# A change to a kernel

A Trainium2 kernel in raw Bass. Each change is traced through the code before it is run; then its result is given, and at the end why.

## The inputs

From the reference program:

~~~python
D_MODEL = 1024
BATCH = 1
SEQ = 512
DEPTH = 1
HEAD_DIM = 64
SB_HEADS = 8
SB_WIDTH = SB_HEADS * HEAD_DIM
RW_HEADS = 8
RW_WIDTH = RW_HEADS * HEAD_DIM
DECAY_LORA = 64
ICLR_LORA = 64
GATE_LORA = 160
N_BRANCHES = 2
SHIFT_WIDTH = 3 * RW_WIDTH + DECAY_LORA + ICLR_LORA + GATE_LORA
IN_COLS = 3 * SB_WIDTH + SHIFT_WIDTH + N_BRANCHES * D_MODEL
N_GROUPS = 4
EXPERTS_PER_GROUP = 8
N_EXPERTS = N_GROUPS * EXPERTS_PER_GROUP
TOP_K_IN_GROUP = 2
D_EXPERT = 512
Q_BLOCK = 128
NORM_EPS = 1e-6
GN_EPS = 64e-5
L2_EPS = 1e-12
kernel_name = 'hybrid_stickbreak_rwkv7_hmoe_block'
_drawn_inputs = setup_inputs
def setup_inputs(seed: int = 0) -> dict:
    key = jax.random.key(seed)
    ks = jax.random.split(key, 32)
    f32 = jnp.float32
    L = DEPTH
    def nrm(k, shape, scale):
        return jax.random.normal(k, shape, f32) * scale
    return {
        'x': nrm(ks[0], (BATCH, SEQ, D_MODEL), 1.0),
        'c': nrm(ks[1], (BATCH, D_MODEL), 1.0),
        'w_mod': nrm(ks[2], (L, D_MODEL, 6 * D_MODEL), 0.5 * D_MODEL ** -0.5),
        'b_mod': nrm(ks[3], (L, 6 * D_MODEL), 0.01),
        'norm_gains': 1.0 + nrm(ks[4], (L, 4, D_MODEL), 0.02),
        'w_in': nrm(ks[5], (L, D_MODEL, IN_COLS), D_MODEL ** -0.5),
        'gate_bias': nrm(ks[6], (L, N_BRANCHES * D_MODEL), 0.01),
        'shift_mu': jax.random.uniform(ks[7], (L, SHIFT_WIDTH), f32),
        'w0': nrm(ks[8], (L, RW_WIDTH), 0.5),
        'w_decay_up': nrm(ks[9], (L, DECAY_LORA, RW_WIDTH), 0.5 * DECAY_LORA ** -0.5),
        'a0': nrm(ks[10], (L, RW_WIDTH), 0.1),
        'w_iclr_up': nrm(ks[11], (L, ICLR_LORA, RW_WIDTH), ICLR_LORA ** -0.5),
        'w_gate_up': nrm(ks[12], (L, GATE_LORA, RW_WIDTH), GATE_LORA ** -0.5),
        'k_k': 0.85 + nrm(ks[13], (L, RW_WIDTH), 0.05),
        'k_a': 1.0 + nrm(ks[14], (L, RW_WIDTH), 0.05),
        'r_k': nrm(ks[15], (L, RW_HEADS, HEAD_DIM), 0.1),
        'lnx_w': 1.0 + nrm(ks[16], (L, RW_WIDTH), 0.02),
        'lnx_b': nrm(ks[17], (L, RW_WIDTH), 0.01),
        'w_o_sb': nrm(ks[18], (L, SB_WIDTH, D_MODEL), SB_WIDTH ** -0.5),
        'w_o_rw': nrm(ks[19], (L, RW_WIDTH, D_MODEL), RW_WIDTH ** -0.5),
        'w_out': nrm(ks[20], (L, D_MODEL, D_MODEL), D_MODEL ** -0.5),
        'w_group': nrm(ks[21], (L, D_MODEL, N_GROUPS), D_MODEL ** -0.5),
        'w_router': nrm(ks[22], (L, D_MODEL, N_EXPERTS), D_MODEL ** -0.5),
        'w_up1': nrm(ks[23], (L, N_EXPERTS, D_MODEL, D_EXPERT), D_MODEL ** -0.5),
        'w_up3': nrm(ks[24], (L, N_EXPERTS, D_MODEL, D_EXPERT), D_MODEL ** -0.5),
        'w_down': nrm(ks[25], (L, N_EXPERTS, D_EXPERT, D_MODEL), D_EXPERT ** -0.5),
    }
def setup_inputs(seed=0):
    import zlib
    import numpy as np
    out = dict(_drawn_inputs(seed))
    spreads = {}
    factors = {'gate_bias': 7.372, 'k_k': 4.407, 'lnx_w': 3.122, 'lnx_b': 8.0}
    for name, (base, spread) in spreads.items():
        noise = np.random.default_rng([zlib.crc32(name.encode()), seed]).standard_normal(out[name].shape)
        drawn = base * np.exp(spread * noise) if base else spread * noise
        out[name] = __import__('jax').numpy.asarray(drawn.astype(out[name].dtype))
    for name, factor in factors.items():
        out[name] = (out[name] * factor).astype(out[name].dtype)
    return out
~~~

## The kernel

This version passes the check below. Parts that the changes do not touch are left out, as marked.

~~~python
from contextlib import ExitStack
import numpy as np
import concourse.bass as bass
from concourse import mybir
F32 = mybir.dt.float32
F32R = mybir.dt.float32r
I32 = mybir.dt.int32
ALU = mybir.AluOpType
ACT = mybir.ActivationFunctionType
AX = mybir.AxisListType.X
P = 128
T = 512
D = 1024
KD = D // P
NT = T // P
# ... lines 16 to 24 left out
CAP = 64
NSET = 3
# ... lines 27 to 41 left out
_widths = [("ident", 128), ("ones", 128), ("eps", 4), ("ntri", 128), ("nones", 128), ("blk", 128), ("before", 128),
# ... lines 43 to 62 left out
def constants():
# ... lines 64 to 71 left out
    put("nones", -np.ones((P, P)))
    put("ones", np.ones((P, P)))
# ... lines 74 to 85 left out
    put("m64", np.broadcast_to(CAP * np.arange(8)[None, :], (P, 8)))
    put("blk18", np.broadcast_to(LOOPED + np.arange(MAXO)[None, :], (P, MAXO)))
    put("dest", np.concatenate([p + P * np.arange(4)[None, :] + T * ch - NOWHERE for ch in range(2)], 1))
    put("slot", p % CAP + CAP * np.array([[0, 1, 2, LAST, LAST + 1]]))
    put("eps", np.broadcast_to(np.array([[1e-6, 64e-5, 1.0, 0.0]]), (P, 4)))
    return m
def build(nc, x, c, w_mod, b_mod, gains, w_in, gate_bias, shift_mu, w0, w_decay_up, a0, w_iclr_up, w_gate_up,
# ... lines 93 to 95 left out
    with ctx:
# ... lines 97 to 105 left out
        with (nc.sbuf_tensor("results", [P, D], F32R) as yo, nc.sbuf_tensor("key_rows", [P, 2, T], F32) as key_rows,
              nc.sbuf_tensor("key_diagonals", [P, 2, NT, P], F32) as key_diag):
            pass
        h_lo_first = sb("h_lower_first", [P, 6, T], F32R)
        with (nc.sbuf_tensor("w_upper", [P, 3, KD, P], F32R) as w_hi, nc.sbuf_tensor("h_lower_last", [P, 2, T], F32R) as h_lo_last,
              nc.sbuf_tensor("w_lower1", [P, 4096], F32R) as w_lo1, nc.sbuf_tensor("w_lower2", [P, 4096], F32R) as w_lo2,
              nc.sbuf_tensor("between0", [P, 6 * 2048], F32), nc.sbuf_tensor("wo1_lower", [P, KD, T], F32R) as wo1_lower,
              nc.sbuf_tensor("between1", [P, 7 * 2048], F32), nc.sbuf_tensor("h_upper", [P, KD, T], F32R) as h_hi):
            pass
        with nc.sbuf_tensor("m_lower", [P, KD, T], F32R) as m_lower:
            pass
        with (nc.sbuf_tensor("over0", [P, 4096], F32), nc.sbuf_tensor("wo0_lower", [P, KD, 512], F32R) as wo0_lower,
              nc.sbuf_tensor("over1", [P, 4096 + 1024], F32), nc.sbuf_tensor("m_upper0", [P, 2, 512], F32R) as m_upper0,
              nc.sbuf_tensor("beside_rows", [P, 2048], F32), nc.sbuf_tensor("m_upper2", [P, 4, 512], F32R) as m_upper2,
              nc.sbuf_tensor("over2", [P, 6 * 2048], F32), nc.sbuf_tensor("wo0_upper0", [P, 4, 512], F32R) as wo0_upper0,
              nc.sbuf_tensor("over3", [P, 2048], F32), nc.sbuf_tensor("wo0_upper1", [P, 4, 512], F32R) as wo0_upper1,
              nc.sbuf_tensor("over4", [P, 2048], F32), nc.sbuf_tensor("m_upper1", [P, 2, 512], F32R) as m_upper1,
              nc.sbuf_tensor("over5", [P, 3072], F32), nc.sbuf_tensor("wo1_upper", [P, KD, 512], F32R) as wo1_upper):
            pass
        with (nc.sbuf_tensor("on0", [P, 3 * 4096 + 2048], F32), nc.sbuf_tensor("orw_upper0", [P, 2, D], F32R) as orw_upper0,
              nc.sbuf_tensor("on1", [P, 6 * 2048], F32), nc.sbuf_tensor("orw_upper1", [P, 2, D], F32R) as orw_upper1,
              nc.sbuf_tensor("on2", [P, 2048], F32), nc.sbuf_tensor("y_lower", [P, FT, T], F32R) as y_lo,
              nc.sbuf_tensor("on3", [P, 3 * 2048], F32), nc.sbuf_tensor("orw_lower1", [P, 2, D], F32R) as orw_lower1):
            pass
        ring = sb("ring", [P, 3, 4096])
        with nc.sbuf_tensor("under_gates", [P, 2 * 2048], F32), nc.sbuf_tensor("gate_upper", [P, 2, KD, P], F32R) as gate_hi:
            pass
        with nc.sbuf_tensor("below", [P, 10 * 2048], F32), nc.sbuf_tensor("sp_parts", [P, 4, ZW], F32R) as sp_parts:
            pass
        with nc.sbuf_tensor("under_back", [P, 12 * 2048 + 512], F32), nc.sbuf_tensor("back", [P, NSET, T], F32R) as back:
            pass
        arena = sb("arena", [P, 17, 2048])
# ... lines 138 to 140 left out
        with nc.sbuf_tensor("h_lower_kept", [P, 2, T], F32R) as h_kept:
# ... lines 142 to 150 left out
        idx_i = sb("idx_i", [CAP, MAXB], I32)
        idx_now = sb("idx_now", [CAP, NSET], I32)
        nblk_i = sb("nblk_i", [1, 24], I32)
        ps = ctx.enter_context(nc.psum_tensor("ps", [P, 8, 512], F32))
        psf = ps[:, :, :].rearrange("p b n -> p (b n)")
        def K(name):
            a, w = CONST[name]
            return cst[:, a:a + w]
# ... lines 159 to 161 left out
        def S(i, n=1):
# ... lines 163 to 165 left out
        eps_rms, eps_gn, one = K("eps")[:, 0:1], K("eps")[:, 1:2], K("eps")[:, 2:3]
# ... lines 167 to 178 left out
        AR = S(s_AR, 2).rearrange("p (f c a t) -> p f c a t", f=FT, c=NCH, a=2)
# ... lines 180 to 189 left out
        x1 = S(s_x1, 2).rearrange("p (t n) -> p t n", t=NT)
        xin, xn = x1, S(s_rows, 2).rearrange("p (t n) -> p t n", t=NT)
# ... lines 192 to 215 left out
        hrow = [S(14, 1)[0:CAP, 0:D], S(14, 1)[0:CAP, D:2 * D], S(13, 1)[0:CAP, D:2 * D]]
        hgT = S(12, 1)[:, 0:512].rearrange("p (k s) -> p k s", k=KD)
        sil, hid, hidT = (S(13, 1)[:, 256 * i:256 * i + 256] for i in range(3))
        acc = x1
# ... lines 220 to 277 left out
        mix_done, osb_evac, gr_evac, merged_ready = sem("mix_done"), sem("osb_evac"), sem("gr_evac"), sem("merged_ready")
        lacc_ready, lcol_done, lcol_evac = sem("lacc_ready"), sem("lcol_done"), sem("lcol_evac")
        modc_turned, rows_moved = sem("modc_turned"), sem("rows_moved")
# ... lines 281 to 285 left out
        logit_done, gsum_ready, oh_ready, rank_done, factor_ready, table_done, route_ready = (sem(n) for n in (
            "logit_done", "gsum_ready", "oh_ready", "rank_done", "factor_ready", "table_done", "route_ready"))
        w_in_sem = [[sem(f"expert_w{m}_in{u}") for m in range(3)] for u in range(NSET)]
        up_half = sem("up_half")
        zeroed, idx_link = sem("zeroed"), sem("idx_link")
# ... lines 291 to 293 left out
        hg_done, hg_ready, up_done, sil_ready, hid_ready, ht_done, ht_ready, down_done, yo_ready = (sem(n) for n in (
            "hg_done", "hg_ready", "up_done", "sil_ready", "hid_ready", "ht_done", "ht_ready", "down_done", "yo_ready"))
        hrow_in = [sem(f"hrow_in{u}") for u in range(NSET)]
        UP_BANK, DOWN_BANK = 2, 3
        BACK_BANK, FIN_BANK = (4, 6, 4, 6), (4, 6, 0, 2)
# ... lines 299 to 329 left out
        before = {}
# ... lines 331 to 409 left out
        def _(sp):
            sp.wait_ge(params_in, 16 * N_SMALL)
            for n, (name, src, width, sl) in enumerate(chunk_table):
# ... lines 413 to 429 left out
                if name == "WO0":
                    sp.wait_ge(sb_gated, KD)
                    sp.wait_ge(rows_moved, 16)
                    for m in range(4):
                        if m in (0, 3):
                            sp.dma_start(rows[:, 0, :] if m == 0 else row_out, mod_dram[m, :].partition_broadcast(P)).then_inc(rows_moved, 16)
                        else:
                            sp.dma_start(V(("SH1", "A1")[m - 1]), mod_dram[m, :].rearrange("(p k) -> p k", k=KD)).then_inc(rows_moved, 16)
# ... lines 438 to 441 left out
            load_expert(sp, 1, 0, 1)
            sp.wait_ge(y_done, NT)
            load_expert(sp, 1, 2, 1)
            sp.wait_ge(y_done, 2 * NT)
            load_expert(sp, 0, 0, 0)
            load_expert(sp, 0, 1, 0)
            load_expert(sp, 1, 1, 1)
            first = lambda i, m: esrc[i][:, bass.ds(2, 1), 2048 * m:2048 * m + 2048].rearrange("p a n -> p (a n)")
            first_down = dn[:, bass.ds(2, 1), :, :].rearrange("p a k n -> p (a k) n")
            sp.wait_ge(x1_ready, 2 * NT)
            for m in range(2):
                sp.dma_start(eset_up[2][0][:, 2048 * m:2048 * m + 2048], first(0, m)).then_inc(w_in_sem[2][m], 16)
# ... lines 454 to 460 stand in the diff
            with sp.Fori(0, LOOPED // NSET - 1) as it:
                for u in range(NSET):
                    sp.wait_ge(up_half, NSET * it + (u + 1))
                    load_expert(sp, u, 0, NSET * it + (NSET + u))
                    sp.wait_ge(up_done, NSET * it + (u + 1))
                    load_expert(sp, u, 1, NSET * it + (NSET + u))
                    sp.wait_ge(down_done, NSET * it + (u + 1))
                    load_expert(sp, u, 2, NSET * it + (NSET + u))
            sp.wait_ge(route_ready, 1)
            n_over = sp.value_load(nblk_i[0:1, 1:2], min_val=0, max_val=MAXO // NSET)
            with sp.If(n_over > 0):
                with sp.Fori(0, n_over) as it:
# ... lines 473 to 503 left out
        def _(pool):
# ... lines 505 to 552 left out
                output_weight_lower(1, k)
            pool.wait_ge(merged_ready, KD)
            nc.gpsimd.memset(S(14), 0.0)
            nc.gpsimd.memset(S(13)[:, D:2 * D], 0.0).then_inc(zeroed, 1)
            pool.wait_ge(zeroed, 1)
            pool.wait_ge(h2_moved, 16 * NT)
            pool.wait_ge(table_ready, 1)
            def gather_rows(u, index):
                nc.gpsimd.indirect_dma_start(
                    out=hrow[u], out_offset=None, in_=h2_dram, in_offset=bass.IndirectOffsetOnAxis(ap=index, axis=0),
                    bounds_check=T - 1, oob_is_err=False).then_inc(hrow_in[u], 16)
            for u in range(1, NSET):
                gather_rows(u, idx_i[:, u:u + 1])
# ... lines 566 to 572 stand in the diff
            nc.gpsimd.tensor_copy(w_now, w_slot[:, 0:NSET]).then_inc(w_now_ready, NSET)
            with pool.Fori(0, again) as it:
                for u in range(NSET):
                    pool.wait_ge(hg_done, NSET * it + (u + 1))
                    nc.gpsimd.tensor_copy(idx_now[:, u:u + 1], idx_i[:, bass.ds(NSET * it + (NSET + u), 1)]).then_inc(idx_link, 1)
                    pool.wait_ge(idx_link, NSET * it + (u + 1))
                    pool.sem_inc(register_pass, 1)
                    gather_rows(u, idx_now[:, u:u + 1])
                    pool.wait_ge(yo_ready, NSET * it + (u + 1))
                    nc.gpsimd.tensor_copy(w_now[:, u:u + 1], w_slot[:, bass.ds(NSET * it + (NSET + u), 1)]).then_inc(w_now_ready, 1)
            for u in range(E - LOOPED):
                pool.wait_ge(hg_done, NSET * again + (u + 1))
                pool.sem_inc(register_pass, 1)
# ... lines 586 to 591 left out
        def _(act):
# ... lines 593 to 626 left out
            def weight_upper(n):
# ... lines 628 to 631 left out
                A(upper(n), chunk(name, KD)[:, ks, cols], ACT.Copy).then_inc(w_rounded, 1)
            weight_upper(0)
            weight_upper(1)
            for k in range(KD):
# ... lines 636 to 644 left out
                A(h_hi[:, k, :], h_first[:, k, :], ACT.Copy).then_inc(h_rounded, 1)
# ... lines 646 to 654 left out
            for n in range(N_RW):
                if n >= 2:
                    act.wait_ge(shifted, n - 1)
                evac(raw[0:32 if n == 2 else P, n % 2, 1:T + 1], ACT.Copy)
# ... lines 659 to 668 left out
            for f in range(FT):
                evac(S4(s_g)[:, f, :], ACT.Copy)
# ... lines 671 to 678 left out
            for f in range(FT):
                weight_upper(N_RW + 4 + f)
                evac(S4(s_q)[:, f, :], ACT.Copy, scale=HD ** -0.5)
            for f in range(FT):
                weight_upper(N_RW + 8 + f)
                evac(S4(s_ka)[:, f, :], ACT.Copy)
            act.wait_ge(tok_src, 1)
            for t in range(NT):
                evac(S4(s_va)[:, t, :], ACT.Copy)
            for n in range(0, 3 * NCH, 2):
# ... lines 689 to 691 left out
                A(dst[0:64, cc, :, :], src[:, :, 0:64], ACT.Copy)
                A(dst[64:128, cc, :, :], src[:, :, 64:128], ACT.Copy).then_inc(tr_act, 1)
            act.wait_ge(lora_in, 16 * 5)
            A(tri_r[:, 0, :], K("ntri"), ACT.Copy)
            A(tri_r[:, 1, :], K("nones"), ACT.Copy).then_inc(lora_tri, 1)
# ... lines 697 to 705 left out
            def round_term(h):
                act.wait_ge(sp_masked, h + 1)
                A(sp_hi[h % 2], e_buf[h % 2], ACT.Copy).then_inc(sp_rounded, 1)
# ... lines 709 to 714 left out
            def values_out(p):
                act.wait_ge(av_all, 2 * p + 2)
                A(S4(s_q)[:, p, :], ps[:, 6, :], ACT.Copy).then_inc(ysb_ready, 1)
# ... lines 718 to 729 left out
            eyeb = K("eye").rearrange("p (o t) -> p o t", o=1).broadcast_to((P, FT * NCH, C))
            for place in (s_X, s_W):
                A(S(place).rearrange("p (g t) -> p g t", t=C), eyeb, ACT.Copy).then_inc(eye_copied, 1)
# ... lines 733 to 736 left out
            def w_out_of_psum(n):
# ... lines 738 to 742 left out
                A(by_parity(chk[s_W][:, n % FT]), ps[:, 0:2, 0:256].rearrange("p h (c t) -> p h c t", t=C),
                  ACT.Copy).then_inc(invw_evac, 1)
            def swap_halves(f):
                act.wait_ge(gram_evac, 3 * f + 1)
                turned = lambda i, a: by_parity(chk[i][a:a + HD, f])[:, 1 - f % 2]
                A(turned(s_XT, HD), turned(s_W, 0), ACT.Copy)
                A(turned(s_XT, 0), turned(s_W, HD), ACT.Copy).then_inc(invt_swap, 1)
            def output_evac(n):
# ... lines 751 to 753 left out
                A(osb[:, n % 2, :], ps[:, 2 + n % 2, :], ACT.Copy).then_inc(osb_evac, 1)
# ... lines 755 to 761 left out
            for n in range(5 * FT):
                w_out_of_psum(n)
                if n % FT == FT - 1:
                    output_evac(n // FT + 3)
                    if n // FT < 3:
                        at = slice(2 * (n // FT), 2 * (n // FT) + 2)
                        A(h_hi[:, at, :], hT[:, at, :], ACT.Copy)
            act.wait_ge(dve_chunk, 8)
            act.wait_ge(sb_gated, KD)
            A(h_kept[:, :, :], hT[:, 6:KD, :], ACT.Copy).then_inc(h_rounded, 1)
            def gate_upper(i):
# ... lines 773 to 778 left out
                A(hi, whole_, ACT.Copy).then_inc(w_rounded, 1)
            gate_upper(0)
            gate_upper(1)
            for b in range(4):
                act.wait_ge(hp_done, 2 * (b // 2) + 2)
                for f0 in range(2):
                    first = 4 * (b // 2) + (b + f0) % 2
                    A(tok[s_H][:, first:first + 3:2, f0::2, :],
                      ps[:, HP_BANK[b], :].rearrange("p (c f d) -> p c f d", c=2, f=FT)[:, :, f0::2, :],
                      ACT.Copy).then_inc(hp_evac, 1)
            act.wait_ge(modc_turned, 1)
            A(shift_row, ps[:, 3, P:P + NG + E], ACT.Copy)
            link(A(prow[0:32, :], ps[0:32, 3, 0:P], ACT.Copy))
            act.dma_start(mod_dram.rearrange("m (f p) -> (m f) p", p=P), prow[0:32, :]).then_inc(rows_moved, 16)
            act.wait_ge(h_split[1], KD // 2 + 1)
            A(h_hi[:, 6:KD, :], hT[:, 6:KD, :], ACT.Copy).then_inc(h_rounded, 1)
# ... lines 795 to 799 left out
            for cc in range(NCH):
# ... lines 801 to 803 left out
                A(SAs[:, cc % 2, :].rearrange("p (g b v) -> p g b v", b=2, v=HD),
                  ps[:, 4:6, 256:384].rearrange("p b (g v) -> p g b v", v=HD), ACT.Copy).then_inc(sa_evac, 1)
                act.wait_ge(yc_done, cc + 1)
                for a in (0, HD):
                    A(S4(s_y)[a:a + HD, :, C * cc:C * cc + C],
                      ps[HD - a:2 * HD - a, 7 if cc % 2 else 0, 0:256].rearrange("p (f t) -> p f t", f=FT),
                      ACT.Copy).then_inc(yc_evac, 1)
# ... lines 811 to 815 left out
            act.dma_start(x1[:, :, :], x.rearrange("o (t p) n -> p (o t) n", p=P)).then_inc(x_in, 16)
# ... lines 817 to 824 left out
            for f in range(FT):
                act.wait_ge(yrw_ready, f + 1)
                A(y_hi[f], S4(s_y)[:, f, :], ACT.Copy).then_inc(h_rounded, 1)
# ... lines 828 to 830 left out
            def output_weight_upper(half, k):
                A(wo_hi[half][k], chunk(("WO1", "WO0")[half], KD)[:, k, :], ACT.Copy).then_inc(w_rounded, 1)
            arrived(act, "WO1")
            for k in range(KD):
                output_weight_upper(0, k)
                act.wait_ge(merged_ready, k + 1)
                A(m_hi[k], merged[:, k, :], ACT.Copy).then_inc(h_rounded, 1)
# ... lines 838 to 846 left out
            for t in range(NT):
# ... lines 848 to 853 left out
                if t == NT - 1:
                    act.wait_ge(x1T_done, NT + 1)
                    A(hT[:, 0:4, P * t:P * t + P], ps[:, 2, :].rearrange("p (k t) -> p k t", k=4), ACT.Copy).then_inc(x1T_evac, 1)
                link(A(squares, x1[:, t, :], ACT.Square, accum_out=V("ss", 8 + t)))
                link(A(V("ss", 8 + t), V("ss", 8 + t), ACT.Ln, scale=1.0 / D, bias=eps_rms))
                A(V("rs", 8 + t), V("ss", 8 + t), ACT.Exp, scale=-0.5).then_inc(rstd2, 1)
                if t < NT - 1:
                    act.wait_ge(x1T_done, t + 1)
                    A(hT[:, :, P * t:P * t + P], psf[:, 1024 * (t % 2):1024 * (t % 2) + D].rearrange("p (k t) -> p k t", k=KD),
                      ACT.Copy).then_inc(x1T_evac, 1)
                act.wait_ge(rstd2, t + 1)
                if t >= 2:
                    act.wait_ge(h2_moved, 16 * t)
                link(A(h2tok[:, t % 2, :], x1[:, t, :], ACT.Copy, scale=V("rs", 8 + t)))
                act.dma_start(h2_dram[P * t:P * t + P, :], h2tok[:, t % 2, :]).then_inc(h2_moved, 16)
# ... lines 869 to 874 stand in the diff
            def expert_act(blocks, weight, loaded=None):
                act.wait_ge(up_done, blocks)
                A(sil, ps[:, UP_BANK, 0:256], ACT.Silu).then_inc(sil_ready, 1)
                if loaded is not None:
                    act.wait_ge(w_now_ready, loaded)
                act.wait_ge(down_done, blocks)
                for a, h in ((0, 0), (HD, 512)):
                    last = A(yo[a:a + HD, h:h + 512], ps[a:a + HD, DOWN_BANK, :], ACT.Copy, scale=weight[a:a + HD, :])
                last.then_inc(yo_upper, 1)
            for u in range(NSET):
                expert_act(u + 1, w_now[:, u:u + 1], NSET)
            with act.Fori(0, again) as it:
                for u in range(NSET):
# ... lines 888 to 891 left out
            def x1_scaled(t):
                A(x1_rows[t], x1_rows[t], ACT.Copy, scale=std2[:, t:t + 1]).then_inc(x1_back, 1)
# ... lines 894 to 906 left out
        def _(dve):
# ... lines 908 to 912 left out
            TT, TS, STT, CP = (nc.vector.tensor_tensor, nc.vector.tensor_scalar, nc.vector.scalar_tensor_tensor,
# ... lines 914 to 921 left out
            def mod_rows_out(j):
                dve.wait_ge(mod_done, j + 1)
                row, half = EARLY[j] // 2, EARLY[j] % 2
                CP(acc_e[:, row, 512 * half:512 * half + 512], ps[:, 5 + j % 2, :]).then_inc(acc_ready, 1)
# ... lines 926 to 949 left out
            CP(par[:, 0:NROW], ps[:, 7, P:P + NROW])
            CP(par[:, PAR["bmod"][0]:PAR["bmod"][0] + 3 * KD], ps[:, 7, 2 * P:2 * P + 3 * KD]).then_inc(par_ready, 1)
# ... lines 952 to 996 left out
            for f in range(FT):
                dve.wait_ge(pa_evac, 15 + f + 1)
                for cc in range(NCH):
                    sl = slice(C * cc, C * cc + C)
                    ins = nc.vector.tensor_tensor_scan(S4(s_cum)[:, f, sl], K("ones")[:, 0:C], S4(s_sig)[:, f, sl], 0.0,
# ... lines 1002 to 1030 left out
            link(CP(PC[:, :], P3(s_P)[:, :, C - 1]))
# ... lines 1032 to 1042 left out
            for n in range(1, 3 * NCH, 2):
# ... lines 1044 to 1046 left out
                CP(dst[0:64, cc, :, :], src[:, :, 0:64])
                CP(dst[64:128, cc, :, :], src[:, :, 64:128]).then_inc(tr_dve, 1)
# ... lines 1049 to 1062 left out
            for j in range(NH):
                dve.wait_ge(lcol_done, j + 1)
                TT(own[:, j % 4], ps[:, LATE_BANK[j], :].rearrange("p (q n) -> p q n", q=4),
                   K("ident").rearrange("p (o n) -> p o n", o=1).broadcast_to((P, 4, P)), ALU.mult).then_inc(lcol_evac, 1)
# ... lines 1067 to 1069 left out
            eyeb = K("eye").rearrange("p (o t) -> p o t", o=1).broadcast_to((P, FT * NCH, C))
            link(CP(P3(s_XT), eyeb))
            dve.wait_ge(eye_copied, 2)
            def mk(name, k=0):
                return K(name)[:, 64 * k:64 * k + 64].rearrange("p (o t) -> p o t", o=1).broadcast_to((P, NCH, C))
# ... lines 1075 to 1101 left out
            def mk4(name, k):
                return K(name)[:, 64 * k:64 * k + 64].rearrange("p (o u t) -> p o u t", o=1, u=1).broadcast_to((P, 2, NCH // 2, C))
# ... lines 1104 to 1122 left out
            for cc in range(NCH):
                if cc == 0:
                    dve.wait_ge(hp_evac, 8)
                    CP(Zs[:, :], tok[s_H][:, 0, :, :].rearrange("p f v -> p (f v)")).then_inc(zc_evac, 1)
# ... lines 1127 to 1131 left out
                if cc < NCH - 1:
                    if cc == 0:
                        dve.wait_ge(st_done, 1)
                        CP(ST[:, 1, :], ps[:, 6, 0:256]).then_inc(st_evac, 1)
# ... lines 1136 to 1166 left out
            dve.wait_ge(rows_moved, 80)
# ... lines 1168 to 1174 left out
            ident3 = K("ident").rearrange("p (o q) -> p o q", o=1)
            io = K("iota64").rearrange("p (o n) -> p o n", o=1)
# ... lines 1177 to 1207 left out
            for t in range(NT):
# ... lines 1209 to 1217 left out
                STT(x1[:, t, 512:1024], y_late[:, t, :], V("rs", 4 + t), x1[:, t, 512:1024], ALU.mult, ALU.add).then_inc(x1_ready, 1)
                STT(x1[:, t, 0:512], y, V("rs", 4 + t), x1[:, t, 0:512], ALU.mult, ALU.add).then_inc(x1_ready, 1)
            dve.wait_ge(x1T_done, NT)
            CP(hT[:, 4:KD, P * (NT - 1):P * NT], ps[:, 3, :].rearrange("p (k t) -> p k t", k=4)).then_inc(x1T_evac, 1)
# ... lines 1222 to 1225 left out
            turn = rt[:, 248:248 + 2 * NT]
            place = rt[:, 200 + 2 * NT * 5:200 + 2 * NT * 6]
            i12 = rt[:, 56:64]
            STT(turn.rearrange("p (c t) -> p c t", c=2), i_g.rearrange("p t o -> p o t").broadcast_to((P, 2, NT)), -float(EG),
# ... lines 1230 to 1236 left out
            link(TT(cmp7, cnt.rearrange("p (o e) -> p o e", o=1).broadcast_to((P, 7, E)),
                    K("m64")[:, 1:8].rearrange("p (m o) -> p m o", o=1).broadcast_to((P, 7, E)), ALU.is_gt))
            link(nc.vector.tensor_reduce(nov.rearrange("p (e o) -> p e o", o=1), cmp7.rearrange("p m e -> p e m"), AX, ALU.add))
            link(nc.vector.tensor_tensor_scan(ends, K("ones")[:, 0:E], nov, float(LOOPED), ALU.mult, ALU.add))
# ... lines 1241 to 1251 left out
            link(TT(c7, o1(rk_).broadcast_to((P, N2, 7)),
                    K("m64")[:, 1:8].rearrange("p (o m) -> p o m", o=1).broadcast_to((P, N2, 7)), ALU.is_ge))
# ... lines 1254 to 1258 left out
            link(STT(rk_, turn, 2.0, rk_, ALU.mult, ALU.add))
            link(STT(rr, q_, -float(CAP), rk_, ALU.mult, ALU.add))
            link(TS(turn, rr, float(CAP), -float(CAP), ALU.is_ge, ALU.mult))
            link(TT(rr, rr, turn, ALU.add))
            TT(R(1168, 512, N2), io[:, :, 0:CAP].broadcast_to((P, N2, CAP)), o1(rr).broadcast_to((P, N2, CAP)), ALU.is_equal)
            ohb = selb.rearrange("p c t b -> p (c t) b")
            for i in range(N2):
                TS(ohb[:, i, :], K("iota64")[:, 0:MAXB], blk_[:, i:i + 1], K("dest")[:, i:i + 1], ALU.is_equal, ALU.mult).then_inc(factor_ready, 1)
# ... lines 1267 to 1269 left out
            link(TT(R(512, 512, N2), R(1168, 512, N2), o1(in_first).broadcast_to((P, N2, CAP)), ALU.mult))
            TT(rsc[:, 1680:1936], rsc[:, 512:768], rsc[:, 768:1024], ALU.add).then_inc(factor_ready, 1)
            dve.wait_ge(table_done, 1)
            second, where = rt[:, 300:300 + MAXB], rt[:, 360:360 + MAXB]
            link(TS(where, ps[:, 3, 0:MAXB], float(NOWHERE), None, ALU.add))
            link(TS(second, where, float(T), -float(T), ALU.is_ge, ALU.mult))
            TT(idx_i[:, :], where[0:CAP], second[0:CAP], ALU.add).then_inc(table_ready, 1)
            link(STT(key, blk_, float(CAP), rr, ALU.mult, ALU.add))
            for c in range(2):
                TT(key_diag[:, c], ident3.broadcast_to((P, NT, P)), o1(key[:, NT * c:NT * c + NT]).broadcast_to((P, NT, P)),
                   ALU.mult).then_inc(factor_ready, 1)
            def rows_turned_in(count):
                dve.wait_ge(hg_done, count)
# ... lines 1283 to 1294 stand in the diff
            link(TT(lt6, K("blk18")[0:1, 0:MAXO:NSET], ends[0:1, E - 1:E].broadcast_to((1, MAXO // NSET)), ALU.is_lt))
            link(nc.vector.tensor_reduce(rt[0:1, 288:289], lt6, AX, ALU.add))
            link(CP(nblk_i[0:1, 1:2], rt[0:1, 288:289]))
            link(TS(nblk_i[0:1, 0:1], rt[0:1, 288:289], float(LOOPED // NSET), None, ALU.add))
            TS(nblk_i[0:1, 20:21], rt[0:1, 288:289], float(LOOPED // NSET - 1), None, ALU.add).then_inc(route_ready, 1)
            dve.wait_ge(gsum_ready, 1)
            gs = o1(rt[:, 64:68])
            link(nc.vector.tensor_reduce(gs, rt[:, 16:32].rearrange("p (t n) -> p t n", t=NT), AX, ALU.add))
            link(STT(rt[:, 68:72], rt[:, 36:40], 1.0, rt[:, 64:68], ALU.add, ALU.mult))
            link(nc.vector.reciprocal(routf[:, 0:4], rt[:, 68:72]))
            link(TT(routf[:, 4:8], routf[:, 0:4], rt[:, 36:40], ALU.mult))
            CP(slot_key, K("slot")[:, 0:NSET]).then_inc(back_step, 1)
            dve.wait_ge(route_ready, 1)
            again = dve.value_load(nblk_i[0:1, 20:21], min_val=LOOPED // NSET - 1, max_val=(LOOPED + MAXO) // NSET - 1)
            def add_back(t, sent):
                dve.wait_ge(back_done, sent)
                TT(two_banks(acc[:, t, :]), two_banks(acc[:, t, :]), ps[:, BACK_BANK[t]:BACK_BANK[t] + 2, :], ALU.add).then_inc(back_added, 1)
# ... lines 1312 to 1319 left out
            def back_rows(u, turn):
                b, slot = back[:, u, :], slot_key[:, u:u + 1]
                if u == 0:
                    dve.wait_ge(back_step, turn_steps * turn + 1)
                TS(b, key_rows[:, 0, :], slot, None, ALU.is_equal).then_inc(back_step, 1)
                dve.wait_ge(back_step, turn_steps * turn + (2 * u + 2))
                STT(b, key_rows[:, 1, :], slot, b.bitcast(F32), ALU.is_equal, ALU.add).then_inc(back_step, 1)
                if u == NSET - 1:
                    dve.wait_ge(back_step, turn_steps * turn + turn_steps)
                    TS(slot_key, slot_key, float(NSET * CAP), None, ALU.add).then_inc(back_step, 1)
            def expert_dve(before, rows, weight, first=False, last=False):
                if not first:
                    add_back(0, NT * before - 3)
                    add_back(1, NT * before - 2)
                rows()
                dve.wait_ge(sil_ready, before + 1)
                TT(hid, sil, ps[:, UP_BANK, 256:512], ALU.mult).then_inc(hid_ready, 1)
# ... lines 1337 to 1343 stand in the diff
                    rows_turned_in(before + 2)
                if not first:
                    add_back(2, NT * before - 1)
                    add_back(3, NT * before)
                yo_lower(before + 1, weight)
            nc.vector.reciprocal(std2, V("rs", 8, NT))
# ... lines 1350 to 1356 stand in the diff
            for u in range(NSET):
                expert_dve(u, lambda: back_rows(u, 0), w_now[:, u:u + 1], first=(u == 0))
            with dve.Fori(0, again) as it:
                for u in range(NSET):
                    expert_dve(NSET * it + (NSET + u), lambda: back_rows(u, it + 1), w_now[:, u:u + 1])
            def back_rows_last(u):
                b, slot = back[:, u, :], K("slot")[:, NSET + u:NSET + u + 1]
                link(TS(b, key_rows[:, 0, :], slot, None, ALU.is_equal))
                STT(b, key_rows[:, 1, :], slot, b.bitcast(F32), ALU.is_equal, ALU.add)
            for u in range(E - LOOPED):
                expert_dve(NSET * again + (NSET + u), lambda: back_rows_last(u), w_slot[:, LAST + u:LAST + u + 1],
                           last=(u == E - LOOPED - 1))
            row2 = row_out.rearrange("p (h n) -> p h n", h=2)
# ... lines 1370 to 1386 left out
        def _(pe):
            mm, tr = nc.tensor.matmul, nc.tensor.transpose
            ident = K("ident")
# ... lines 1390 to 1399 left out
            def mod_columns(i):
                pe.wait_ge(acc_ready, i + 1)
                row, half = EARLY[i] // 2, EARLY[i] % 2
                for k in range(4 * half, 4 * half + 4):
                    last = mm(ps[:, 7, KD * row + k:KD * row + k + 1], acc_e[:, row, P * k:P * k + P], K("ones")[:, 0:1],
                              start=True, stop=True, skip_group_check=True)
# ... lines 1406 to 1476 left out
            for f in range(FT):
# ... lines 1478 to 1481 left out
                mm(ps[:, 6 + f % 2, :], K("blk"), S4(s_kk2)[:, f, :], start=True, stop=True).then_inc(pd_done, 1)
            for n in range(N_RW + 1, len(proj_tiles)):
                project(n)
            def bonus_sums():
                pe.wait_ge(bonus_in, 1)
                for f in range(FT):
                    if f >= 2:
                        pe.wait_ge(bonus_ready, f - 1)
                    mm(ps[:, 6 + f % 2, :], K("blk"), S4(s_bonus)[:, f, :], start=True, stop=True).then_inc(pd_done, 1)
# ... lines 1491 to 1520 left out
            def scores(p):
                if p >= 1:
                    pe.wait_ge(att_ready, 2 * p)
                for j in (0, 1, 3, 2):
                    for a in (0, HD):
                        o = (1536 if a else 0) + OFF[j]
                        last = mm(psf[:, o:o + WID[j]], S4(s_ka)[a:a + HD, p, P * j:P * j + P],
                                  S4(s_q)[a:a + HD, p, P * j:T], start=(j != 3), stop=True, skip_group_check=True)
                last.then_inc(z_done, 1)
            def sums(h):
                pe.wait_ge(sp_split, h + 1)
                for j in range(NT):
                    for jj in range(j, NT):
                        o = 1536 * (h % 2) + OFF[j] + P * (jj - j)
                        for sp in (sp_hi[h % 2], sp_lo[h % 2]):
                            last = mm(psf[:, o:o + WID[jj]], tri_r[:, 0 if jj == j else 1, :],
                                      sp[:, OFF[jj]:OFF[jj] + WID[jj]], start=False, stop=True, skip_group_check=True)
                last.then_inc(cum_done, 1)
            def values(p):
                pe.wait_ge(gs_evac, 2 * p + 2)
                pe.wait_ge(att_masked, 2 * p + 2)
                for j in range(NT):
                    for a in (0, HD):
                        h = 2 * p + a // HD
                        last = mm(ps[a:a + HD, 6, P * j:T], S4(s_va)[:, j, HD * h:HD * h + HD],
                                  e_buf[h % 2][:, OFF[j]:OFF[j] + WID[j]], start=(j == 0), stop=(j == NT - 1),
                                  skip_group_check=True)
# ... lines 1548 to 1602 left out
            def late_sum(j):
# ... lines 1604 to 1606 left out
                mm(ps[:, LATE_BANK[j], :], K("ones"), acc_l[j], start=True, stop=True).then_inc(lcol_done, 1)
# ... lines 1608 to 1610 left out
            for f in range(FT):
                def products(src, o):
                    for cc in range(NCH):
                        for a in (0, HD):
                            last = mm(psf[a:a + HD, o + P * cc:o + P * cc + P], chk[src][a:a + HD, f, cc, :],
                                      AR[a:a + HD, f, cc, :, :].rearrange("p a t -> p (a t)"), start=True, stop=True,
                                      skip_group_check=True)
# ... lines 1618 to 1628 left out
                for cc in range(NCH):
                    for a in (0, HD):
                        last = mm(ps[a:a + HD, 4 + f % 2, C * cc:C * cc + C], AR[a:a + HD, f, cc, 0, :],
                                  chk[s_B][a:a + HD, f, cc, :], start=True, stop=True, skip_group_check=True)
# ... lines 1633 to 1641 left out
            def w_product(n):
# ... lines 1643 to 1647 left out
                for cc in range(NCH):
                    for a in (0, HD):
                        o = other_half(f, cc, a)
                        last = mm(ps[o:o + HD, cc % 2, C * (cc // 2):C * (cc // 2) + C], chk[s_MT][a:a + HD, f, cc, :],
                                  chk[s_X][a:a + HD, f, cc, :], start=True, stop=True, skip_group_check=True)
                last.then_inc(invw_done, 1)
            def x_product(n):
# ... lines 1655 to 1657 left out
                for cc in range(NCH):
                    for a in (0, HD):
                        i = other_half(f, cc, a)
                        last = mm(ps[a:a + HD, 4 + cc % 2, C * (cc // 2):C * (cc // 2) + C], chk[s_XT][i:i + HD, f, cc, :],
                                  chk[s_W][i:i + HD, f, cc, :], start=True, stop=True, skip_group_check=True)
                last.then_inc(invx_done, 1)
            def xt_product(n):
# ... lines 1665 to 1667 left out
                for cc in range(NCH):
                    for a in (0, HD):
                        last = mm(ps[a:a + HD, 6 + n % 2, C * cc:C * cc + C], chk[s_W][a:a + HD, f, cc, :],
                                  chk[s_XT][a:a + HD, f, cc, :], start=True, stop=True, skip_group_check=True)
# ... lines 1672 to 1688 left out
            for k in range(KD):
                last = mm(ps[:, 3, P:P + NG + E], K("ones"), shift_wr[:, k, :], start=(k == 0), stop=(k == KD - 1),
                          skip_group_check=True)
            last.then_inc(modc_turned, 1)
            for cc in range(NCH):
                at = 256 * (cc % 4 // 2)
                for f in range(FT):
                    bank = HP_BANK[2 * (cc // 4) + (f + cc) % 2]
                    for a in (0, HD):
                        q = other_half(f, cc, a)
                        last = mm(ps[q:q + HD, bank, at + HD * f:at + HD * f + HD], chk[s_Mak][a:a + HD, f, cc, :],
                                  tok[s_Vt][a:a + HD, cc, f, :], start=True, stop=True, skip_group_check=True)
# ... lines 1701 to 1703 left out
            for cc in range(NCH):
# ... lines 1705 to 1709 left out
                if cc:
                    pe.wait_ge(st_evac, cc)
                    for f, a in fa:
                        o = other_half(f, cc, a)
                        last = mm(ps[o:o + HD, 4 + f % 2, HD * (f // 2):HD * (f // 2) + HD], AR[a:a + HD, f, cc, 0, :],
                                  cur[a:a + HD, HD * f:HD * f + HD], start=True, stop=True, skip_group_check=True)
# ... lines 1716 to 1718 left out
                for f, a in fa:
                    i = other_half(f, cc, a)
                    last = mm(ps[a:a + HD, 4 + f % 2, 256 + HD * (f // 2):256 + HD * (f // 2) + HD], chk[s_XT][i:i + HD, f, cc, :],
                              Zs[i:i + HD, HD * f:HD * f + HD], start=True, stop=True, skip_group_check=True)
# ... lines 1723 to 1731 left out
                for f in range(FT):
                    for step in range(3):
                        for a in (0, HD):
                            if step < 2 and cc < NCH - 1:
                                turn, rows_, cols = (tok[s_Bt], sa, slice(HD * f, HD * f + HD)) if step == 0 else (
                                    tok[s_Kt], tok[s_Vt][:, cc, f, :], slice(0, HD))
                                last = mm(ps[a:a + HD, 6, HD * f:HD * f + HD], turn[a:a + HD, cc, f, :], rows_[a:a + HD, cols],
                                          start=(step == 0), stop=(step == 1), skip_group_check=True)
                                if (f, step, a) == (FT - 1, 1, HD):
                                    last.then_inc(st_done, 1)
                            if step > 0 or cc:
                                turn, moved = ((cur[:, HD * f:HD * f + HD], AR[:, f, cc, 1, :]),
                                               (sa[:, HD * f:HD * f + HD], chk[s_Mrb][:, f, cc, :]),
                                               (tok[s_Vt][:, cc, f, :], chk[s_Mrk][:, f, cc, :]))[step]
                                last = mm(ps[HD - a:2 * HD - a, yb, HD * f:HD * f + HD], turn[a:a + HD], moved[a:a + HD],
                                          start=(step == (0 if cc else 1)), stop=(step == 2), skip_group_check=True)
                last.then_inc(yc_done, 1)
            pe.wait_ge(yc_evac, 2 * NCH)
            for f in range(FT):
                mm(ps[:, GN_BANK[f], :], K("blk"), S4(s_y)[:, f, :], start=True, stop=True).then_inc(gn_sum, 1)
            pe.wait_ge(st_evac, NCH - 1)
            pe.wait_ge(zc_evac, NCH)
            for f in range(FT):
# ... lines 1755 to 1757 left out
                mm(ps[:, GN_BANK[4 + f], :], K("blk"), S4(s_y2)[:, f, :], start=True, stop=True).then_inc(gn_sqsum, 1)
# ... lines 1759 to 1775 left out
            def transposes_x1(t):
                if t:
                    pe.wait_ge(x1T_evac, t)
                for half in (1, 0):
                    pe.wait_ge(x1_ready, 2 * t + 2 - half)
                    for k in range(4 * half, 4 * half + 4):
                        last = tr(psf[:, 1024 * (t % 2) + P * k:1024 * (t % 2) + P * k + P], x1[:, t, P * k:P * k + P], ident)
                    if t == NT - 1 or half == 0:
                        last.then_inc(x1T_done, 1)
            def router_logits(t):
                pe.wait_ge(x1T_evac, t + 1 if t < NT - 1 else NT + 1)
                for k in range(KD):
                    last = mm(ps[:, 4 + t, 0:NG + E], hT[:, k, P * t:P * t + P], wr[:, k, :], start=(k == 0),
                              stop=(k == KD - 1), skip_group_check=True)
# ... lines 1790 to 1811 left out
            def idle_products(count):
                for _ in range(count):
                    mm(ps[:, 1, :], K("ones"), cst[:, 0:512], start=True, stop=True, skip_group_check=True)
# ... lines 1815 to 1820 left out
            def ranks(t0):
                pe.wait_ge(oh_ready, t0 // 2 + 1)
                mm(ps[:, 4, E * t0:E * (t0 + 2)], K("before"), oh[:, t0:t0 + 2, :], start=(t0 == 0), stop=False, skip_group_check=True)
                for q in (t0, t0 + 1):
                    last = mm(ps[:, 4, E * (q + 1):E * (NT + 1)].rearrange("p (t e) -> p t e", e=E), K("ones"),
                              oh[:, q:q + 1, :].broadcast_to((P, NT - q, E)), start=False, stop=(q == NT - 1), skip_group_check=True)
                return last
            ranks(0)
            ranks(2).then_inc(rank_done, 1)
            idle_products(3)
            for ch in range(2):
                ohr = rview(1168 + 256 * ch, 256, 4)
                for t in range(NT):
                    pe.wait_ge(factor_ready, NT * ch + t + 1)
                    for hf in range(2):
                        last = mm(ps[64 * hf:64 * hf + 64, 3, 0:MAXB], ohr[:, t, :], selb[:, ch, t, :], start=(ch == 0 and t == 0),
                                  stop=(ch == 1 and t == NT - 1))
# ... lines 1838 to 1848 stand in the diff
                hv = hrow[u].rearrange("p (q k) -> p k q", k=KD)
                for k in range(KD):
                    last = tr(ps[:, 0, CAP * k:CAP * k + CAP], hv[:, k, :], ident[0:CAP, 0:CAP])
                last.then_inc(hg_done, 1)
            def send_back(u, t, bank):
                for h in range(2):
                    ins = mm(ps[:, bank + h, :], back[:, u, P * t:P * t + P], yo[:, 512 * h:512 * h + 512], start=True, stop=True)
                return ins
            def expert_up(u, it, before):
                pe.wait_ge(hg_ready, NSET * it + (u + 1))
                pe.wait_ge(w_in_sem[u][0], it * 32 + 32)
                for k in range(KD):
                    if k == KD // 2:
                        last.then_inc(up_half, 1)
                        if before is not None:
                            pe.wait_ge(yo_ready, before)
                            pe.wait_ge(back_added, NT * before - 3)
                            for t in range(2):
                                send_back((u - 1) % NSET, t, BACK_BANK[t]).then_inc(back_done, 1)
# ... lines 1868 to 1872 left out
            def expert_down(u, it, before):
                pe.wait_ge(hid_ready, NSET * it + (u + 1))
                for j in range(2):
                    last = tr(ps[:, 1, P * j:P * j + P], hid.rearrange("p (n j) -> p j n", j=2)[:, j, :], ident)
                last.then_inc(ht_done, 1)
                if before is not None:
                    pe.wait_ge(back_added, NT * before - 1)
                    for t in (2, 3):
                        send_back((u - 1) % NSET, t, BACK_BANK[t]).then_inc(back_done, 1)
                pe.wait_ge(ht_ready, NSET * it + (u + 1))
                pe.wait_ge(w_in_sem[u][2], it * down_in(u) + down_in(u))
                hv2 = hidT.rearrange("p (j h s) -> p j h s", j=2, h=2)
                for k in range(4):
                    wd = eset_down[u][k // 2].rearrange("p (k n) -> p k n", k=2)
                    for hf in range(2):
# ... lines 1888 to 1897 stand in the diff
                    for t in range(NT):
                        pe.wait_ge(factor_ready, 2 * NT + 3 + NT * c + t + 1)
                        for hf in range(2):
# ... lines 1901 to 1912 stand in the diff
            pe.wait_ge(route_ready, 1)
            again = pe.value_load(nblk_i[0:1, 20:21], min_val=LOOPED // NSET - 1, max_val=(LOOPED + MAXO) // NSET - 1)
            with pe.Fori(0, again) as it:
                for u in range(NSET):
                    expert(u, it + 1, NSET * it + (NSET + u))
            expert(0, again + 1, NSET * again + NSET)
            expert(1, again + 1, NSET * again + (NSET + 1), last=True)
            pe.wait_ge(yo_ready, NSET * again + (NSET + 2))
            pe.wait_ge(back_added, NT * NSET * again + (NT * (NSET + 1) + 1))
            pe.sem_inc(register_pass, 1)
            for t in range(NT):
                send_back(1, t, FIN_BANK[t]).then_inc(fin_sum, 1)
_INS = ['x', 'c', 'w_mod', 'b_mod', 'norm_gains', 'w_in', 'gate_bias', 'shift_mu', 'w0', 'w_decay_up', 'a0',
# ... lines 1926 to 1942 left out
~~~

## The check

Each version is built for the chip and then run in the instruction-level simulator with its race detector on. The run must end, and the outputs must be finite and agree with the reference within bounds. A version can fail by a data race, a semaphore race, a deadlock, NaN or inf, wrong values, a read of memory that it has not written, or a refusal by the build. The simulator fills memory that was never written with NaN and refuses most reads of bytes that still belong to an earlier tile.

## Change 1, to the kernel above

~~~diff
--- before.py
+++ after.py
@@ -454,7 +454,7 @@
             sp.dma_start(eset_down[2][0], first_down[:, 0, :]).then_inc(w_in_sem[2][2], 16)
             sp.wait_ge(logit_done, NT)
             sp.wait_ge(h2_moved, 16 * NT)
-            sp.wait_ge(hg_done, 1)
+            sp.wait_ge(hrow_in[0], 16)
             for m in range(2):
                 sp.dma_start(eset_up[2][1][:, 2048 * m:2048 * m + 2048], first(1, m)).then_inc(w_in_sem[2][m], 16)
             sp.dma_start(eset_down[2][1], first_down[:, 1, :]).then_inc(w_in_sem[2][2], 16)
@@ -566,7 +566,7 @@
             pool.wait_ge(route_ready, 1)
             again = pool.value_load(nblk_i[0:1, 20:21], min_val=LOOPED // NSET - 1, max_val=(LOOPED + MAXO) // NSET - 1)
             pool.wait_ge(x1T_done, NT + 1)
-            pool.wait_ge(hg_done, 1)
+            pool.wait_ge(table_done, 2)
             nc.gpsimd.memset(S(3), 0.0)
             nc.gpsimd.memset(S(4), 0.0).then_inc(zeroed, 1)
             pool.wait_ge(table_ready, 2)
@@ -869,6 +869,8 @@
             act.wait_ge(oh_ready, 2)
             A(rt[:, 16:32], rt[:, 0:16], ACT.Exp)
             A(rt[:, 36:40], rt[:, 32:36], ACT.Exp).then_inc(gsum_ready, 1)
+            act.wait_ge(table_done, 2)
+            A(hrow[0][:, 0:512], ps[0:CAP, 0, :], ACT.Copy).then_inc(hrow_in[0], 8)
             act.wait_ge(route_ready, 1)
             nc.scalar.preload_act_table_set("silu_and_others")
             again = act.value_load(nblk_i[0:1, 20:21], min_val=LOOPED // NSET - 1, max_val=(LOOPED + MAXO) // NSET - 1)
@@ -1283,12 +1285,14 @@
                 for k in range(KD):
                     last = TS(hgT[:, k, :], ps[:, 0, CAP * k:CAP * k + CAP], V("A1", k), V("SH1", k), ALU.mult, ALU.add)
                 last.then_inc(hg_ready, 1)
-            rows_turned_in(1)
+            dve.wait_ge(table_done, 2)
+            CP(hrow[0][:, 512:1024], ps[CAP:2 * CAP, 0, :]).then_inc(hrow_in[0], 8)
             ov = ovb
             b18 = K("blk18")[0:1, :].rearrange("p (m o) -> p m o", o=1).broadcast_to((1, MAXO, E))
             link(TT(ov[0:1], ends[0:1].rearrange("p (o e) -> p o e", o=1).broadcast_to((1, MAXO, E)), b18, ALU.is_le))
             over_e = rt[0:1, 260:260 + MAXO]
             link(nc.vector.tensor_reduce(over_e.rearrange("p (m o) -> p m o", o=1), ov[0:1], AX, ALU.add))
+            rows_turned_in(1)
             link(TS(over_e, over_e, float(E - 1), None, ALU.min))
             link(CP(nblk_i[0:1, 2:2 + MAXO], over_e))
             lt6 = rt[0:1, 280:280 + MAXO // NSET]
@@ -1337,7 +1341,7 @@
                 dve.wait_ge(ht_done, before + 1)
                 CP(hidT, ps[:, 1, 0:256]).then_inc(ht_ready, 1)
                 if first:
-                    dve.wait_ge(table_done, 3)
+                    dve.wait_ge(table_done, 4)
                     CP(w_slot, ps[:, BACK_BANK[0], 0:MAXB]).then_inc(table_ready, 1)
                     dve.wait_ge(table_ready, 2)
                 if not last:
@@ -1350,7 +1354,7 @@
             ohw = selw.rearrange("p c t b -> p (c t) b")
             for i in range(N2):
                 TS(ohw[:, i, :], K("iota64")[:, 0:MAXB], blk_[:, i:i + 1], routf[:, i:i + 1], ALU.is_equal, ALU.mult).then_inc(factor_ready, 1)
-            dve.wait_ge(table_done, 2)
+            dve.wait_ge(table_done, 3)
             CP(key_rows[:, :, :], ps[:, BACK_BANK[1]:BACK_BANK[1] + 2, :]).then_inc(back_added, 1)
             dve.wait_ge(back_added, 1)
             dve.wait_ge(zeroed, 2)
@@ -1838,11 +1842,10 @@
             last.then_inc(table_done, 1)
             pe.wait_ge(factor_ready, 2 * NT + 1)
             picked = rview(1680, 256, 4)
-            for k in range(KD):
-                for t in range(NT):
-                    last = mm(ps[:, 0, CAP * k:CAP * k + CAP], x1[:, t, :].rearrange("p (q k) -> p k q", k=KD)[:, k, :], picked[:, t, :],
-                              start=(t == 0), stop=(t == NT - 1), skip_group_check=True)
-            last.then_inc(hg_done, 1)
+            for t in range(NT):
+                for h in range(2):
+                    last = mm(ps[CAP * h:CAP * h + CAP, 0, :], picked[:, t, :], x1[:, t, 512 * h:512 * h + 512], start=(t == 0), stop=(t == NT - 1))
+            last.then_inc(table_done, 1)
             def turn_rows(u, count):
                 pe.wait_ge(hrow_in[u], count * 16)
                 pe.sem_inc(register_pass, 1)
@@ -1888,10 +1891,6 @@
                         last = mm(ps[64 * hf:64 * hf + 64, DOWN_BANK, :], hv2[:, k % 2, k // 2, :],
                                   wd[:, k % 2, 512 * hf:512 * hf + 512], start=(k == 0), stop=(k == 3))
                 last.then_inc(down_done, 1)
-            for c in range(2):
-                pe.wait_ge(factor_ready, 2 * NT + 1 + c + 1)
-                last = mm(ps[:, BACK_BANK[1] + c, :], K("ones"), key_diag[:, c].rearrange("p t q -> p (t q)"), start=True, stop=True)
-            last.then_inc(table_done, 1)
             def slot_weights():
                 for c in range(2):
                     ohr = rview(1168 + 256 * c, 256, 4)
@@ -1901,12 +1900,17 @@
                             last = mm(ps[64 * hf:64 * hf + 64, BACK_BANK[0], 0:MAXB], ohr[:, t, :], selw[:, c, t, :],
                                       start=(c == 0 and t == 0), stop=(c == 1 and t == NT - 1))
                 last.then_inc(table_done, 1)
+            turn_rows(0, 1)
+            for c in range(2):
+                pe.wait_ge(factor_ready, 2 * NT + 1 + c + 1)
+                last = mm(ps[:, BACK_BANK[1] + c, :], K("ones"), key_diag[:, c].rearrange("p t q -> p (t q)"), start=True, stop=True)
+            last.then_inc(table_done, 1)
             def expert(u, turn, before, last=False):
                 expert_up(u, turn, before)
                 if before is None:
                     slot_weights()
                 if not last:
-                    turn_rows((u + 1) % NSET, turn + 1)
+                    turn_rows((u + 1) % NSET, turn + (1 if u + 1 < NSET else 2))
                 expert_down(u, turn, before)
             for u in range(NSET):
                 expert(u, 0, u if u else None)
~~~

### Trace

1. The hunks in order.
 - SP: the wait before loading `eset_up[2][1]` moves from `hg_done` 1 to `hrow_in[0]` 16.
 - Pool: the wait before memsets of `S(3)` and `S(4)` moves from `hg_done` 1 to `table_done` 2.
 - ACT: new copy of `ps[0:CAP, 0, :]` into `hrow[0][:, 0:512]`, +8 on `hrow_in[0]`.
 - DVE: new copy of `ps[CAP:2 * CAP, 0, :]` into `hrow[0][:, 512:1024]`, +8; `rows_turned_in(1)` moves down.
 - DVE: `table_done` waits go 3 to 4 and 2 to 3.
 - PE: the 32 products into bank 0 become 8 products, giving `table_done` instead of `hg_done`.
 - PE: the `key_diag` sums move behind a new `turn_rows(0, 1)`; the `turn_rows` count becomes turn+1 or turn+2.

2. `table_done` counts. The PE order is now: selb sums (1), picks (2), key rows (3), `slot_weights` inside `expert(0, 0, None)` (4). The DVE waits are 1 for `where`, 2 for the copy, 3 for `key_rows`, 4 for `w_slot`. All match, and all increments come from the PE alone.

3. New products. `picked[:, t, :]` has K=128 and M=64; the moving operand `x1[:, t, 512h:512h+512]` has N=512, one bank. The outputs are partitions 0-63 for h=0 and 64-127 for h=1 of bank 0. Could the interleaved groups clear each other's bits? The Trainium skill's PSUM page gives the zero region as bank × the quadrants written; h=0 has quadrants 0-1 and h=1 has 2-3, so they are apart. Values: row s of half h is the sum of picked[token, s]·x1[token, n], the same sum as before, untransposed.

4. Evacuation. ACT reads bank 0 on quadrants 0-1 and DVE on quadrants 2-3, possibly at once. The same page says different quadrants of one bank do not collide. The DVE copy moves partitions 64-127 to 0-63; the passing ACT copy from `ps[HD - a:2 * HD - a, ...]` into `S4(s_y)[a:a + HD, ...]` shifts by 64 similarly, and the DVE source and destination are one tensor each. Both wait for `table_done` 2, hence for the picks. The operands are F32 and legal.

5. Transposition. `turn_rows(0, 1)` waits for `hrow_in[0]` ≥ 16, which needs both 8s, so bank 0 has been read before `tr` overwrites it. `hv` is `p (q k) -> p k q`, the same column split the removed products used on `x1`. The result is `[P, 64]` per k in bank 0, as `rows_turned_in` reads it. `hg_done` becomes 1 here, so the total is unchanged.

6. Counts of `hrow_in`. Turn 0: u=0 calls `turn_rows(1, 1)` for 16, u=1 calls `turn_rows(2, 1)` for 16, u=2 calls `turn_rows(0, 2)` for 32. The first copies give 16 and Pool's loop trip 0 gives 16 more, after `hg_done` 1. Middle, it=3 (turn 4): u=2 asks `hrow_in[0]` for 96; the start plus five gathers (trips 0-4) give 96. Last: in the final trip turn = again, u=2 asks for again+2 units, meaning the start, `again` loop gathers, and one tail gather. The tail body of Pool is partly left out and unchanged. Can a later gather meet the first wait early? The gather waits for `hg_done` 1, behind that wait, so no.

7. Deadlock. The DVE emits the `key_diag` `factor_ready` increments before its new wait. ACT needs `table_done` 2 only, from the PE, before `route_ready`. The PE at `turn_rows(0, 1)` needs ACT and DVE, neither of which waits for anything behind it. The DVE's `rows_turned_in(1)` then gets its `hg_done`. No cycle appears.

8. SP and Pool waits. `hrow_in[0]` 16 follows `table_done` 2, so the picks have read `picked` and `x1` either way. Pool's `table_done` 2 gives the same guarantee. `ov[0:1]` is now written before `hg_done` 1 but after `table_done` 2, so the picks are finished.

9. First writers of `hrow[0]`. `hrow[0]` is `S(14, 1)[0:CAP, 0:D]`. Pool also writes it: `nc.gpsimd.memset(S(14), 0.0)`, followed by `memset(S(13)[:, D:2 * D], 0.0).then_inc(zeroed, 1)`. Before the change the only later writers of `hrow[0]` were Pool's own gathers, behind `pool.wait_ge(zeroed, 1)`. Now ACT and DVE write it. What orders the memset before them?

10. Outgoing signals of Pool after the memset, all printed up to the `w_now` copy: `zeroed` 1, `hrow_in[1]` and `hrow_in[2]` from the two gathers, `zeroed` 2, `w_now_ready`. The ACT copy follows `act.wait_ge(oh_ready, 2)` and `table_done` 2. The DVE copy follows `table_done` 1 and 2. The PE's picks follow `factor_ready`, which comes from the DVE. The first printed PE wait on `hrow_in[1]` is in `expert(0, ...)`, later. The only printed DVE wait on `zeroed` is `dve.wait_ge(zeroed, 2)`, after the `key_rows` copy, thus after the new copy. ACT's `w_now_ready` wait is later still.

11. Could an indirect chain close it? Pool's `output_weight_lower(1, k)` feeds the output projection, but those instructions stand before the memset, so their increments say nothing of it. The waits `h2_moved` and `table_ready` are incoming to Pool. Pool could be arbitrarily late with the memset of `S(14)` while DVE, PE and ACT run to `table_done` 2. Some DVE, ACT and PE lines between are left out; no printed increment other than `zeroed` or `hrow_in` could carry the order, and nothing before the change needed ACT or DVE to have it here. The overlap is partitions 0-63, columns 0-1023 of slot 14: a write against a write. The SBUF stays unordered there.

12. Weighing. Arithmetic, counts, banks and waits hold in the new path. The pair left open is the Pool memset of `S(14)` against the ACT and DVE copies into `hrow[0]`. In time the memset is probably far earlier, so the values would likely be right, but the detector goes by order, not time. A left-out wait on `zeroed` would be a rescue. The forecast is a data race in SBUF, found at the first of the two copies.

Verdict before the run: it fails with a data race (chance of passing: 27 in 100).

### Result

The version failed with a data race.

~~~text
RaceCondition: Single-core race (core 0)
WRITE(arena) without proper synchronization with prior op WRITE(arena) which is Pool instruction #128, but this WRITE is only synchronized with Pool instructions through #127.
Prior Instruction I-598 :  PL Memset wait:S[merged_ready]>=8 out=[dt.float32@arena_set+28672:[[34816, 128], [1, 2048]]] mode=Const constant=0 
Current Instruction I-1503 : ACT Activation out=[dt.float32@arena_set+28672:[[34816, 64], [1, 512]]] in=[dt.float32@ps_set:[[4096, 64], [1, 512]], 0, 1, 0] func=ActivationFunctionType.Copy  update:S[hrow_in0]+=8
~~~

## Trying a fix

Steps 9 to 12 found it: I-598, Pool #128, is `nc.gpsimd.memset(S(14), 0.0)`; I-1503 is ACT's copy into `hrow[0]`, synchronized only through #127. DVE's copy has the same gap. Each copy needs its own wait for `zeroed` 1, raised behind that memset.

~~~diff
--- before.py
+++ after.py
@@ -871,4 +871,5 @@
             A(rt[:, 36:40], rt[:, 32:36], ACT.Exp).then_inc(gsum_ready, 1)
             act.wait_ge(table_done, 2)
+            act.wait_ge(zeroed, 1)
             A(hrow[0][:, 0:512], ps[0:CAP, 0, :], ACT.Copy).then_inc(hrow_in[0], 8)
             act.wait_ge(route_ready, 1)
@@ -1287,4 +1288,5 @@
                 last.then_inc(hg_ready, 1)
             dve.wait_ge(table_done, 2)
+            dve.wait_ge(zeroed, 1)
             CP(hrow[0][:, 512:1024], ps[CAP:2 * CAP, 0, :]).then_inc(hrow_in[0], 8)
             ov = ovb
~~~

Pool raises `zeroed` to 1 on the memset issued after that of `S(14)`, so both copies come behind the fill. Pool waits for `zeroed` 1 itself before its second increment, so that increment cannot race with the new waits. The first increment needs only `merged_ready`, so no cycle is expected. A second fault in the new transposition or the shifted `hrow_in` counts could still be hidden, but the printed counts agree. Chance of passing: 84 in 100.

The patched version stopped with an error in the simulator.

~~~text
RuntimeError: Attempt to update semaphore #246 hrow_in0 in software dma but it must start at 0 and instead its value is 16
~~~

### A second try, on top of the first

The first fault is gone; another that it hid shows. `hrow_in0` holds 16 when the simulator meets its first software DMA, and that DMA wants 0. ACT and DVE each add 8 for their copies; Pool's `gather_rows(0, ...)` in trip 0 follows `hg_done` 1, hence follows both. The `then_inc(hrow_in[0], 8)` lines set it off; step 6 counted them but missed the start value. The Trainium skill's DMA page asks for a dedicated semaphore, 0 at first DMA use. The repair must signal the copies elsewhere. `gsum_ready` has one printed increment, by ACT, and one printed wait; two more make 3, without allocating another semaphore. SP, DVE and the first `turn_rows` wait for 3, and the `hrow_in` counts return to gathers alone.

~~~diff
--- before.py
+++ after.py
@@ -455,5 +455,5 @@
             sp.wait_ge(logit_done, NT)
             sp.wait_ge(h2_moved, 16 * NT)
-            sp.wait_ge(hrow_in[0], 16)
+            sp.wait_ge(gsum_ready, 3)
             for m in range(2):
                 sp.dma_start(eset_up[2][1][:, 2048 * m:2048 * m + 2048], first(1, m)).then_inc(w_in_sem[2][m], 16)
@@ -872,5 +872,5 @@
             act.wait_ge(table_done, 2)
             act.wait_ge(zeroed, 1)
-            A(hrow[0][:, 0:512], ps[0:CAP, 0, :], ACT.Copy).then_inc(hrow_in[0], 8)
+            A(hrow[0][:, 0:512], ps[0:CAP, 0, :], ACT.Copy).then_inc(gsum_ready, 1)
             act.wait_ge(route_ready, 1)
             nc.scalar.preload_act_table_set("silu_and_others")
@@ -1289,5 +1289,5 @@
             dve.wait_ge(table_done, 2)
             dve.wait_ge(zeroed, 1)
-            CP(hrow[0][:, 512:1024], ps[CAP:2 * CAP, 0, :]).then_inc(hrow_in[0], 8)
+            CP(hrow[0][:, 512:1024], ps[CAP:2 * CAP, 0, :]).then_inc(gsum_ready, 1)
             ov = ovb
             b18 = K("blk18")[0:1, :].rearrange("p (m o) -> p m o", o=1).broadcast_to((1, MAXO, E))
@@ -1304,5 +1304,5 @@
             link(TS(nblk_i[0:1, 0:1], rt[0:1, 288:289], float(LOOPED // NSET), None, ALU.add))
             TS(nblk_i[0:1, 20:21], rt[0:1, 288:289], float(LOOPED // NSET - 1), None, ALU.add).then_inc(route_ready, 1)
-            dve.wait_ge(gsum_ready, 1)
+            dve.wait_ge(gsum_ready, 3)
             gs = o1(rt[:, 64:68])
             link(nc.vector.tensor_reduce(gs, rt[:, 16:32].rearrange("p (t n) -> p t n", t=NT), AX, ALU.add))
@@ -1849,6 +1849,9 @@
                     last = mm(ps[CAP * h:CAP * h + CAP, 0, :], picked[:, t, :], x1[:, t, 512 * h:512 * h + 512], start=(t == 0), stop=(t == NT - 1))
             last.then_inc(table_done, 1)
-            def turn_rows(u, count):
-                pe.wait_ge(hrow_in[u], count * 16)
+            def turn_rows(u, count=None):
+                if count is None:
+                    pe.wait_ge(gsum_ready, 3)
+                else:
+                    pe.wait_ge(hrow_in[u], count * 16)
                 pe.sem_inc(register_pass, 1)
                 hv = hrow[u].rearrange("p (q k) -> p k q", k=KD)
@@ -1903,5 +1906,5 @@
                                       start=(c == 0 and t == 0), stop=(c == 1 and t == NT - 1))
                 last.then_inc(table_done, 1)
-            turn_rows(0, 1)
+            turn_rows(0)
             for c in range(2):
                 pe.wait_ge(factor_ready, 2 * NT + 1 + c + 1)
@@ -1913,5 +1916,5 @@
                     slot_weights()
                 if not last:
-                    turn_rows((u + 1) % NSET, turn + (1 if u + 1 < NSET else 2))
+                    turn_rows((u + 1) % NSET, turn + 1)
                 expert_down(u, turn, before)
             for u in range(NSET):
~~~

`hrow_in[0]` is now raised by gathers alone and stands at 0 before trip 0. Turn 0 with u=2 asks for 16, which that trip gives; turn `again` asks for `again` + 1, given by the loop and the tail gather. ACT's exponential and the two copies make `gsum_ready` 3, and every printed wait counts all three. A left-out use of `gsum_ready`, or a later fault not yet reached, remains the risk; it seems small. Chance of passing: 83 in 100.

The patched version passed the check.

The run confirms that the patched version passes, though not on a chip; no run tested either new wait alone. The patch cures both faults, and the copies keep their place beside each other. In the first forecast, "needs only `merged_ready`" is too strong: Pool first runs lines left out. In the second, "the tail gather" also rests on left-out Pool lines. No further place to mend shows.

## Why change 1 failed

The deciding rule, that two writes of the same bytes on different engines need a semaphore path, comes from the first message and from the Trainium skill's architecture page, where engines run in parallel and synchronise only through semaphores. In the passing kernel the printed later writers of `hrow[0]` were Pool's own gathers, behind `pool.wait_ge(zeroed, 1)`.

The second fault has its own rule, from the second message and the skill's DMA page: a semaphore that software DMAs raise has to stand at 0 when the first of them uses it. Before the change, the printed increments of `hrow_in[0]` were those of the gathers. Counting both 8s into it kept the totals consistent and still broke this rule. Moving the copies to `gsum_ready` separates the counts; it does not order the memset.

On a chip a late memset could zero the picked rows. That is a real hazard by the skill page, though the memset stands far earlier in the program; not run.

The trace in hindsight. The forecast was right. Steps 9 to 11 decided it, and step 11 rested partly on left-out lines; the result settles that none carried the order for ACT. The DVE copy lacked the same wait and was likely racing too, but no message names it.

Step 6 fell short. Its total for turn 4, 6 × 16 = 96 from the start plus five gathers, adds up, but it passed over the value at which the first gather on `hrow_in[0]` finds the semaphore, so a second fault lay behind the first. Step 12 took this over: the totals did hold, but the memset pair was not the only fault left open in the new path. Step 6 also tested the PE's wait on `hrow_in[0]` and not SP's wait for 16 against the later gather. That pair was safe in order: the gather follows `hg_done` 1, hence the PE's wait for both 8s, so its increment comes after those that SP counted. In the patched version SP waits for `gsum_ready` 3 instead.

To carry over. When a change gives a buffer new writers on other engines, look for every earlier write or read of the same bytes by another engine or a DMA, such as the clearing memset of the whole slot here, and trace a semaphore path from it to each new writer; a wait inside the old writer's engine does not by itself cover them. Check too that a semaphore which software DMAs raise stands at 0 when the first of them uses it, so that no earlier increment is left standing on it.
